# A change to a kernel

A Trainium2 kernel in raw Bass. Each change is traced through the code before it is run; then its result is given, and at the end why.

## The inputs

From the reference program:

~~~python
D_MODEL = 1024
BATCH = 1
SEQ = 512
DEPTH = 2
DEC_BATCH = 8
DEC_SEQ = 1
PAST_LEN = 4096
PAGE_SIZE = 128
N_MIXERS = 2
N_A_LAYERS = (DEPTH + 1) // 2
N_B_LAYERS = DEPTH // 2
D_CONV = D_MODEL
CONV_A_W = 3
D_RNN = D_MODEL
N_RG_BLOCKS = 8
RG_BLOCK = D_RNN // N_RG_BLOCKS
CONV_B_W = 4
RG_C = 8.0
N_GROUPS = 4
EXP_PER_GROUP = 8
N_EXPERTS = N_GROUPS * EXP_PER_GROUP
TOP_K = 2
D_EXPERT = 512
MOE_BLOCK = 128
ALPHA = (2.0 * DEPTH) ** 0.25
BETA = (8.0 * DEPTH) ** -0.25
LN_EPS = 1e-5
kernel_name = "hybrid_shortconv_rglru_hmoe_step"
~~~

The reference program's inputs, by name, type and shape:

~~~text
x_prompt: float32 [1, 512, 1024]
x_sample: float32 [8, 1, 1024]
state_conv_a: float32 [1, 8, 2, 1024]
state_conv_b: float32 [1, 8, 3, 1024]
state_h: float32 [1, 8, 1024]
a_w_in: float32 [1, 1024, 3072]
a_conv_w: float32 [1, 3, 1024]
a_w_out: float32 [1, 1024, 1024]
b_w_in: float32 [1, 1024, 2048]
b_conv_w: float32 [1, 4, 1024]
b_conv_b: float32 [1, 1024]
b_gate_a_w: float32 [1, 8, 128, 128]
b_gate_a_b: float32 [1, 1024]
b_gate_x_w: float32 [1, 8, 128, 128]
b_gate_x_b: float32 [1, 1024]
b_lambda: float32 [1, 1024]
b_w_out: float32 [1, 1024, 1024]
ln1_g: float32 [2, 1024]
ln1_b: float32 [2, 1024]
ln2_g: float32 [2, 1024]
ln2_b: float32 [2, 1024]
moe_w_group: float32 [2, 1024, 4]
moe_w_expert: float32 [2, 1024, 32]
moe_w_gate: float32 [2, 32, 1024, 512]
moe_w_up: float32 [2, 32, 1024, 512]
moe_w_down: float32 [2, 32, 512, 1024]
~~~

## The kernel

This version passes the check below. Parts that the changes do not touch are left out, as marked.

~~~python
from contextlib import ExitStack
import concourse.bass as bass
from concourse import mybir
F32 = mybir.dt.float32
BF16 = mybir.dt.bfloat16
I32 = mybir.dt.int32
ALU = mybir.AluOpType
ACT = mybir.ActivationFunctionType
AX = mybir.AxisListType.X
P = 128
D = 1024
KT = D // P
SEQ = 512
DEC = 8
T = SEQ + DEC
TT = 104
NT = T // TT
LAST = SEQ - (NT - 1) * TT
HALF = T // 2
DEPTH = 2
ALPHA = (2.0 * DEPTH) ** 0.25
LN_EPS = 1e-5
RG_C = 8.0
GELU_C = 0.7978845608028654
GELU_A = 0.044715
GROUPS = 4
EPG = 8
NE = GROUPS * EPG
TOPK = 2
FE = 512
FT = FE // P
FH = FE // 2
ROWS = 64
CAP = 48
OVER = T * TOPK // CAP
NBLK = NE + OVER
MAXQ = -(-T // CAP) - 1
RING = 9
SLOT = KT * FE
BIG = 1.0e30
NOROW = 4096
WA, WB = 3, 4
R_SA = 0
R_WA = R_SA + DEC * (WA - 1)
R_SB = R_WA + WA
R_H = R_SB + DEC * (WB - 1)
R_WB = R_H + DEC
R_BB = R_WB + WB
R_GA = R_BB + 1
R_GX = R_GA + 1
R_LAM = R_GX + 1
NROW = R_LAM + 1
U_IN = (KT, KT // 2 + 1)
U_OUT = 2
POS_IN = (0, U_IN[0] + U_OUT + 3 * NE)
POS_OUT = (POS_IN[0] + U_IN[0], POS_IN[1] + U_IN[1])
POS_EXP = (POS_OUT[0] + U_OUT, POS_OUT[1] + U_OUT)
UNROLL = 3
HEAD = UNROLL
FIRST_BANK = (0, 2, 4, 6, 0)
WARM = 12
TRIPS = (NE - HEAD - 1) // UNROLL
TAIL = range(HEAD + TRIPS * UNROLL, NE)
def ring_slot(pos):
    return pos % RING
def unit_dmas(pos):
    if pos == 0:
        return 1
    if pos < U_IN[0]:
        return 3
    return 2 if POS_IN[1] <= pos < POS_OUT[1] else 1
def load_target(pos):
    return sum(16 * unit_dmas(p) for p in range(pos % RING, pos + 1, RING))
def residual_target(q, i):
    return 16 * (i // 2 + 1) + (16 if q == 0 and i == NT - 1 else 0)
def z_buffers(q):
    return 2 if q % 2 == 0 else 4
def tiles_of(q, j):
    return len(range(j, NT, z_buffers(q)))
def x_out_target(q, i):
    n = z_buffers(q)
    return 16 * (tiles_of(q, i % n) * (q // 2) + i // n + 1) + (16 if q == 2 * DEPTH - 1 and i == NT - 1 else 0)
def rows_target(l, j, n):
    return 32 * (l * len(range(j, NE, UNROLL)) + n)
def build(nc, a, outs):
    y_prompt, y_sample, na_p, na_s, nb_p, nb_s, nh_p, nh_s = outs
    with ExitStack() as ctx:
        def sb(name, shape, dt=F32):
            return ctx.enter_context(nc.sbuf_tensor(name, shape, dt))
        def sem(name):
            return ctx.enter_context(nc.semaphore(name))
        def sems(name, n):
            return [sem(f"{name}{i}") for i in range(n)]
        x1_dram = [nc.dram_tensor(f"x1_{l}", [T, D], F32).ap() for l in range(DEPTH)]
        x2_dram = nc.dram_tensor("x2_0", [T, D], F32).ap()
        rows_dram = nc.dram_tensor("yrows", [NBLK * CAP, D], F32).ap()
        ring = sb("ring", [P, RING, SLOT])
        A = sb("A", [P, KT * T])
        Bt = sb("Bt", [P, KT * T])
        C = sb("C", [P, 6 * D])
        feat = sb("feat", [P, KT, NROW])
        wr = sb("wr", [P, KT, GROUPS + NE])
        ident = sb("ident", [P, P])
        conv0 = sb("conv0", [P, DEPTH, KT, DEC])
        spx = sb("spx", [P, 6, KT])
        new_cols = sb("new_cols", [P, KT, 20])
        before = sb("before", [TT, TT], BF16)
        ones = sb("ones", [TT, TT], BF16)
        iota = sb("iota", [TT, max(CAP, NBLK)])
        thr = sb("thr", [TT, MAXQ])
        tokid = sb("tokid", [TT, NT])
        rev = sb("rev", [TT, NE])
        ones_f = sb("ones_f", [TT, NE])
        unused = sb("unused", [TT, DEPTH])
        half_neg = sb("half_neg", [TT, 1])
        wts = sb("wts", [TT, TOPK * NT])
        slot_i = sb("slot_i", [TT, TOPK * NT], I32)
        idx = sb("idx", [CAP, NBLK], I32)
        cur = sb("cur", [CAP, 1], I32)
        over_i = sb("over_i", [1, OVER + 1], I32)
        stat = sb("stat", [TT, 2, 16])
        ps = ctx.enter_context(nc.psum_tensor("ps", [P, 8, 512], F32))
        xT = A[:, :].rearrange("p (k t) -> p k t", k=KT)
        hT = Bt[:, :].rearrange("p (k t) -> p k t", k=KT)
        xtok = C[:TT, 0:NT * D].rearrange("p (i d) -> p i d", i=NT)
        rowt = Bt[:NROW, 0:D]
        tmp = [C[:, i * T:(i + 1) * T] for i in range(9)]
        pad = C[:, 9 * T:10 * T + WB - 1]
        zero = Bt[:, 3 * D:4 * D]
        gain, shift = C[:TT, 0:D], C[:TT, D:2 * D]
        z_all = [C[:TT, (2 + i) * D:(3 + i) * D] for i in range(2)] + [Bt[:TT, i * D:(i + 1) * D] for i in range(2)]
        res = [C[:TT, (4 + i) * D:(5 + i) * D] for i in range(2)]
        r2 = [Bt[:TT, (2 + i) * D:(3 + i) * D] for i in range(2)]
        def zt(q, i):
            return z_all[i % z_buffers(q)]
        x1T = [A[:, i * 832:(i + 1) * 832].rearrange("p (k t) -> p k t", k=KT) for i in range(2)]
        new_rows = A[:20, 2048:2048 + D]
        rt = [0]
        def route(shape):
            n = 1
            for s in shape[1:]:
                n *= s
            v = Bt[:shape[0], rt[0]:rt[0] + n]
            rt[0] += n
            if len(shape) == 3:
                v = v.rearrange("p (a b) -> p a b", a=shape[1])
            if len(shape) == 4:
                v = v.rearrange("p (a b c) -> p a b c", a=shape[1], b=shape[2])
            return v
# ... lines 150 to 194 left out
        L = range(DEPTH)
# ... lines 196 to 267 left out
        def prompt_rows(i):
            return TT if i < NT - 1 else LAST
        def x_out(q, i):
            return x_outs[q % 2][i % z_buffers(q)]
        def all_out(engine, q):
            for j in range(z_buffers(q)):
                last = max(range(j, NT, z_buffers(q)))
                engine.wait_ge(x_out(q, j), x_out_target(q, last))
        def all_rows_out(engine, l):
            for j in range(UNROLL):
                engine.wait_ge(y_out[j], rows_target(l + 1, j, 0))
        block = ctx.enter_context(nc.Block())
        @block.sync
        def _(sp):
            def room(pos, off=0):
                if pos >= RING:
                    sp.wait_ge(freed, pos - RING + 1 + off)
            def expert(l, pos, e, off=0):
                for u, w in enumerate((gates, ups, downs)):
                    room(pos + u, off)
                    s = ring_slot(pos + u)
                    out = ring[:, s, :] if u < 2 else ring[:, s, :].rearrange("p (m n) -> p m n", m=FT)
                    sp.dma_start(out, w[l][e]).then_inc(loaded[s], 16)
            def input_unit0(c):
                for j in range(3):
                    out = ring[:, ring_slot(c), :KT * 3 * P].rearrange("p (k j q) -> p k j q", k=KT, j=3)
                    sp.dma_start(out[:, :, j, :], w_in0[:, :, j, c, :]).then_inc(loaded[ring_slot(c)], 16)
            def first_unit(j):
                out = ring[:, 0, :KT * 3 * P].rearrange("p (k j q) -> p k j q", k=KT, j=3)
                sp.dma_start(out[:, :, j, :], w_in0[:, :, j, 0, :]).then_inc(first_in[2 - j] if j else loaded[0], 16)
            def input_unit1(m):
                pos = POS_IN[1] + m
                room(pos)
                for j in range(2):
                    out = ring[:, ring_slot(pos), :].rearrange("p (k j q) -> p k j q", k=KT, j=2)
                    sp.dma_start(out[:, :, j, :], w_in1[:, :, j, m, :]).then_inc(loaded[ring_slot(pos)], 16)
            def prompt_in(i):
                sp.dma_start(xtok[:, i, :], a["x_prompt"][0, i * TT:(i + 1) * TT, :]).then_inc(x_in[i], 16)
# ... lines 306 to 311 left out
            for l in L:
# ... lines 313 to 315 left out
                else:
# ... lines 317 to 321 left out
                    room(pos)
                    for j, w in enumerate((w_ga, w_gx)):
                        out = ring[:, ring_slot(pos), j * D:(j + 1) * D].rearrange("p (n q) -> p n q", n=KT)
                        sp.dma_start(out, w).then_inc(loaded[ring_slot(pos)], 16)
# ... lines 326 to 342 left out
                with sp.If(n_over > 0):
                    sp.wait_ge(y_mm[l], NE)
                    with sp.Fori(0, n_over) as o:
                        sp.wait_ge(v_y[l], o + 1)
                        e = sp.value_load(over_i[0:1, bass.ds(o, 1)], min_val=0, max_val=NE - 1)
                        for u, w in enumerate((gates, ups, downs)):
                            out = ring[:, u, :] if u < 2 else ring[:, u, :].rearrange("p (m n) -> p m n", m=FT)
                            sp.dma_start(out, w[l][e]).then_inc(v_load[l], 16)
# ... lines 351 to 353 left out
        def _(pool):
            n = [0]
            def step(ins):
                n[0] += 1
                ins.then_inc(pool_c, 1)
                pool.wait_ge(pool_c, n[0])
# ... lines 360 to 378 left out
            def root(q, i):
                pool.wait_ge(var_ok, NT * q + i + 1)
                st = stat[:, i % 2, :]
                pool.tensor_tensor(st[:, 15:16], st[:, 14:15], half_neg[:, :], ALU.pow).then_inc(rstd_ok, 1)
            for l in L:
                for i in range(NT):
                    root(2 * l, i)
                all_out(pool, 2 * l)
                pool.wait_ge(state_out, 16 * (4, 8)[l])
                pool.wait_ge(logit_mm, NT * (l + 1))
                pool.wait_ge(idx_ok[l], 1)
                for e in range(NE):
                    if e >= UNROLL:
                        pool.wait_ge(t_mm[l], e - UNROLL + 1)
                    pool.indirect_dma_start(
                        out=xg[e % UNROLL][:CAP], out_offset=None, in_=x1_dram[l],
                        in_offset=bass.IndirectOffsetOnAxis(ap=idx[:, e:e + 1], axis=0),
                        bounds_check=T - 1, oob_is_err=False,
                    ).then_inc(gath[UNROLL * l + e % UNROLL], 16)
                pool.wait_ge(idx_ok[l], 2)
                n_over = pool.value_load(over_i[0:1, OVER:OVER + 1], min_val=0, max_val=OVER)
                with pool.If(n_over > 0):
                    pool.wait_ge(t_mm[l], NE)
                    with pool.Fori(0, n_over) as o:
                        pool.tensor_copy(cur[:, 0:1], idx[:, bass.ds(o + NE, 1)]).then_inc(v_cur[l], 1)
                        pool.wait_ge(v_cur[l], o * 2 + 1)
                        pool.tensor_tensor(unused[:, l:l + 1], half_neg[:, :], half_neg[:, :],
                                           ALU.mult).then_inc(v_cur[l], 1)
                        pool.indirect_dma_start(
                            out=xg[0][:CAP], out_offset=None, in_=x1_dram[l],
                            in_offset=bass.IndirectOffsetOnAxis(ap=cur[:, 0:1], axis=0),
                            bounds_check=T - 1, oob_is_err=False,
                        ).then_inc(v_gath[l], 16)
                        pool.wait_ge(v_y[l], o + 2)
                    pool.wait_ge(over_done[l], 1)
                pool.nop()
                all_rows_out(pool, l)
                q = 2 * l + 1
                for i in range(NT + 1):
                    if i < NT:
                        if i >= 2:
                            pool.wait_ge(z_done, NT * q + i - 1)
                        if i >= z_buffers(q):
                            pool.wait_ge(x_out(q, i), x_out_target(q, i - z_buffers(q)))
                            if l == 0:
                                pool.wait_ge(turned[1], i - z_buffers(q) + 1)
                        for k, r in enumerate((zt(q, i), r2[i % 2])):
                            c = k * NT + i
                            pool.indirect_dma_start(
                                out=r, out_offset=None, in_=rows_dram,
                                in_offset=bass.IndirectOffsetOnAxis(ap=slot_i[:, c:c + 1], axis=0),
                            ).then_inc(pick_in[2 * l + i % 2], 16)
                    if i >= 1:
                        root(q, i - 1)
        @block.tensor
        def _(pe):
            def product(bank, lhs, rhs, first=False):
                for k in range(KT):
                    mm = pe.matmul(bank, lhs(k), rhs(k), start=(k == 0), stop=(k == KT - 1))
                    if k == 0 and first:
                        mm.then_inc(freed, 1)
                return mm
            def first_turn(i):
                pe.wait_ge(x_in[i], 16 if i < NT - 1 else 32)
                if i == NT - 1:
                    pe.wait_ge(setup_dve, 1)
                    pe.wait_ge(setup_act, 1)
                turn_tile(xtok[:, i, :], FIRST_BANK[i], 0, i).then_inc(setup_mm, 1)
            def turn_tile(x, bank0, q, i):
                xv = x.rearrange("r (p k) -> r k p", k=KT)
                for k in range(KT):
                    mm = pe.transpose(ps[:, bank0 + k // 4, (k % 4) * TT:(k % 4 + 1) * TT], xv[:, k, :],
                                      ident[:TT, :TT])
                return mm
            def warm(n):
                for _ in range(n):
                    pe.matmul(ps[:, 3, :P], ident[:, :], ident[:, :], start=True, stop=True)
            def conv_product(c, j, n, hf, first=False):
                s = ring_slot(c)
                return product(ps[:, 2 * (n % 4) + hf, :HALF],
                               lambda k: ring[:, s, (k * 3 + j) * P:(k * 3 + j + 1) * P],
                               lambda k: xT[:, k, hf * HALF:(hf + 1) * HALF], first=first)
            pe.wait_ge(consts, 1)
            warm(2 * WARM)
            for i in (0, 2, 1, 3, 4):
                first_turn(i)
            pe.wait_ge(setup_dve, NT)
            pe.wait_ge(setup_act, NT)
            pe.wait_ge(first_in[1], 16)
            conv_product(0, 1, 0, 0)
            conv_product(0, 1, 0, 1).then_inc(mm_in[0], 1)
            pe.wait_ge(first_in[0], 16)
            conv_product(0, 2, 1, 0)
            conv_product(0, 2, 1, 1).then_inc(mm_in[0], 1)
            pe.wait_ge(row_in, 16 * 9)
            for r in range(KT):
                mm = pe.transpose(ps[:, 7, r * NROW:(r + 1) * NROW], rowt[:, r * P:(r + 1) * P],
                                  ident[:NROW, :NROW])
            mm.then_inc(setup_mm, 1)
            pe.wait_ge(loaded[0], load_target(0))
            conv_product(0, 0, 2, 0)
            conv_product(0, 0, 2, 1).then_inc(mm_in[0], 1)
            pe.wait_ge(setup_dve, NT + 1)
            for c in range(1, KT):
                s = ring_slot(c)
                pe.wait_ge(loaded[s], load_target(c))
                for jj, j in enumerate((1, 2, 0)):
                    n = 3 * c + jj
                    if n >= 4:
                        pe.wait_ge((ev_a[0], ev_b[0], h_done[0])[(n - 4) % 3], (n - 4) // 3 + 1)
                    conv_product(c, j, n, 0, first=(jj == 0))
                    conv_product(c, j, n, 1).then_inc(mm_in[0], 1)
            def input_product(c, jj, hf):
                pos = POS_IN[1] + c // 2
                s = ring_slot(pos)
                pe.wait_ge(loaded[s], load_target(pos))
                col = (1 - jj) * 2 * P + (c % 2) * P
                return product(ps[:, 2 * jj + hf, :HALF],
                               lambda k: ring[:, s, k * FE + col:k * FE + col + P],
                               lambda k: xT[:, k, hf * HALF:(hf + 1) * HALF],
                               first=(c % 2 == 0 and jj == 0 and hf == 0))
            EARLY = KT - 2
            def out_part(l, i, lo, hi, first=False):
                ends = []
                for nh in range(2):
                    s = ring_slot(POS_OUT[l] + nh)
                    if i == 0:
                        pe.wait_ge(loaded[s], load_target(POS_OUT[l] + nh))
                    for k in range(lo, hi):
                        mm = pe.matmul(ps[:TT, 2 * (i % 2) + nh, :], hT[:, k, i * TT:(i + 1) * TT],
                                       ring[:, s, k * 512:(k + 1) * 512], start=(k == 0), stop=(k == KT - 1))
                        if first and nh == 0 and k == lo:
                            mm.then_inc(freed, 1)
                    ends.append(mm)
                return ends
            for l in L:
                if l == 1:
                    def rg_gates(c):
                        s = ring_slot(POS_IN[1] + KT // 2)
                        pe.wait_ge(xc_done, c + 1)
                        if c == 0:
                            pe.wait_ge(loaded[s], load_target(POS_IN[1] + KT // 2))
                        else:
                            pe.wait_ge(sig_ok, 2 * c)
                        for g in range(2):
                            for hf in range(2):
                                mm = pe.matmul(ps[:, 4 + 2 * g + hf, :HALF],
                                               ring[:, s, g * D + c * P:g * D + (c + 1) * P],
                                               tmp[6 + c % 2][:, hf * HALF:(hf + 1) * HALF],
                                               start=True, stop=True)
                                if c == KT - 1 and g == 0 and hf == 0:
                                    mm.then_inc(freed, 1)
                            mm.then_inc(mm_gate, 1)
                    pe.wait_ge(turned_sb[1], NT)
                    for c in range(KT):
                        for jj in range(2):
                            if c >= 1:
                                pe.wait_ge((ev_a[1], ev_b[1])[jj], c)
                                input_product(c, jj, 0)
                            input_product(c, jj, 1).then_inc(mm_in[1], 1)
                        if c >= 1:
                            rg_gates(c - 1)
                pe.wait_ge(h_done[l], KT - 1 if l == 0 else EARLY)
                if l == 1:
                    pe.wait_ge(ev_a[1], KT)
# ... lines 544 to 550 left out
                def turn(i):
                    pe.wait_ge(x_done, NT * q + i + 1)
                    if i >= 1:
                        pe.wait_ge(turned_sb[q], i)
                    turn_tile(zt(q, i), 4, q, i).then_inc(turned[q], 1)
                def logits(i):
                    pe.wait_ge(turned_sb[q], i + 1)
                    for k in range(KT):
                        mm = pe.matmul(ps[:TT, 6, i * (GROUPS + NE):(i + 1) * (GROUPS + NE)],
                                       x1T[i % 2][:, k, :], wr[:, k, :], start=(k == 0), stop=(k == KT - 1))
                    mm.then_inc(logit_mm, 1)
# ... lines 562 to 599 left out
                def overflow_rows():
                    pe.wait_ge(hot_ok, 2 * l + 2)
                    for c in range(TOPK * NT):
                        mm = pe.matmul(ps[:CAP, 5, :OVER], rowover[:, c, :], blkhot[:, c, :],
                                       start=(c == 0), stop=(c == TOPK * NT - 1))
                    mm.then_inc(idx_mm, 1)
                def turn_rows(x, done, free=False):
                    xv = x.rearrange("r (p k) -> r k p", k=KT)
                    for k in range(KT):
                        mm = pe.transpose(ps[:, 0, k * ROWS:(k + 1) * ROWS], xv[:, k, :], ident[:ROWS, :ROWS])
                        if free and k == 0:
                            mm.then_inc(freed, 1)
                    mm.then_inc(done, 1)
                def project(u, slot, free):
                    for k in range(KT):
                        for hf in range(2):
                            col = k * FE + hf * FH
                            mm = pe.matmul(ps[hf * ROWS:(hf + 1) * ROWS, 1, u * FH:(u + 1) * FH],
                                           xgT[:, k, :], ring[:, slot, col:col + FH],
                                           start=(k == 0), stop=(k == KT - 1))
                            if free and (k, hf) in ((0, 0), (KT - 1, 1)):
                                mm.then_inc(freed, 1)
                    return mm
                def turn_hidden(done, free=False):
                    for c in range(2):
                        mm = pe.transpose(ps[:, 4, c * P:(c + 1) * P], h[:, c * P:(c + 1) * P], ident[:, :])
                        if free and c == 0:
                            mm.then_inc(freed, 1)
                    mm.then_inc(done, 1)
                def down(slot, done):
                    for m in range(FT):
                        at = (m % 2) * P + (m // 2) * ROWS
                        for nh in range(2):
                            mm = pe.matmul(ps[nh * ROWS:(nh + 1) * ROWS, 2, :], hidT[:, at:at + ROWS],
                                           ring[:, slot, m * D + nh * 512:m * D + (nh + 1) * 512],
                                           start=(m == 0), stop=(m == FT - 1))
                    mm.then_inc(done, 1)
                def expert(e, e0, trip=0, more=True, first=False):
# ... lines 638 to 640 left out
                    pe.wait_ge(loaded[slots[0]], load_target(pos) + trip * 16)
                    project(0, slots[0], True)
                    pe.wait_ge(loaded[slots[1]], load_target(pos + 1) + trip * 16)
                    b = (e0 + 1) % UNROLL
                    if more:
                        pe.wait_ge(gath[UNROLL * l + b], 16 * ((e0 + 1) // UNROLL + 1) + trip * 16)
                    project(1, slots[1], False).then_inc(gu_mm[l], 1)
                    if more:
                        turn_rows(xg[b], t_mm[l], True)
                    if first:
                        overflow_rows()
                    pe.wait_ge(hid_ok[l], e + 1)
                    turn_hidden(h_mm[l], not more)
                    pe.wait_ge(loaded[slots[2]], load_target(pos + 2) + trip * 16)
                    pe.wait_ge(h_sb[l], e + 1)
                    pe.wait_ge(y_act[l], e)
                    down(slots[2], y_mm[l])
                warm(WARM)
                pe.wait_ge(gath[UNROLL * l], 16)
                turn_rows(xg[0], t_mm[l])
                for e in range(HEAD):
                    expert(e, e, first=(e == 0))
                with pe.Fori(0, TRIPS) as i:
                    for j in range(UNROLL):
                        expert(i * UNROLL + (HEAD + j), HEAD + j, i)
                for e in TAIL:
                    expert(e, e, more=(e < NE - 1))
                pe.wait_ge(idx_ok[l], 2)
                n_over = pe.value_load(over_i[0:1, OVER:OVER + 1], min_val=0, max_val=OVER)
                with pe.If(n_over > 0):
                    pe.wait_ge(y_act[l], NE)
                    pe.matmul(ps[:ROWS, 1, :ROWS], ident[:, :ROWS], ident[:, :ROWS], start=True,
                              stop=True).then_inc(v_y[l], 1)
                    with pe.Fori(0, n_over) as o:
                        pe.wait_ge(v_gath[l], o * 16 + 16)
                        pe.matmul(ps[:ROWS, 1, :ROWS], ident[:, :ROWS], ident[:, :ROWS], start=True, stop=True)
                        turn_rows(xg[0], v_tmm[l])
                        pe.wait_ge(v_tsb[l], o + 1)
                        pe.wait_ge(v_load[l], o * 48 + 48)
                        project(0, 0, False)
                        project(1, 1, False).then_inc(v_gu[l], 1)
                        pe.wait_ge(v_hid[l], o + 1)
                        turn_hidden(v_hmm[l])
                        pe.wait_ge(v_hsb[l], o + 1)
                        down(2, v_y[l])
                        pe.wait_ge(v_ya[l], o + 1)
                pe.nop()
                if l == 0:
                    for i in range(NT):
                        pe.wait_ge(x_done, NT + i + 1)
                        if i >= 1:
                            pe.wait_ge(turned_sb[1], i)
                        turn_tile(zt(1, i), 4, 1, i).then_inc(turned[1], 1)
                        if i in (2, 3):
                            pe.wait_ge(turned_sb[1], 3)
                            pe.wait_ge(y_act[0], NE)
                            input_product(0, i - 2, 0)
        @block.scalar
        def _(act):
            n = [0]
            def step(ins):
                n[0] += 1
                ins.then_inc(act_c, 1)
                act.wait_ge(act_c, n[0])
            def rows_in(r, k, src):
                act.dma_start(rowt[r:r + k, :], src).then_inc(row_in, 16)
            for i in (2, 3):
                act.dma_start(xtok[:, i, :], a["x_prompt"][0, i * TT:(i + 1) * TT, :]).then_inc(x_in[i], 16)
            act.dma_start(xtok[LAST:TT, NT - 1, :], a["x_sample"][:, 0, :]).then_inc(x_in[NT - 1], 16)
            rows_in(R_SA, DEC * 2, a["state_conv_a"][0].rearrange("b w d -> (b w) d"))
            rows_in(R_WA, WA, a["a_conv_w"][0])
            rows_in(R_SB, DEC * 3, a["state_conv_b"][0].rearrange("b w d -> (b w) d"))
            rows_in(R_H, DEC, a["state_h"][0])
            rows_in(R_WB, WB, a["b_conv_w"][0])
            for r, name in ((R_BB, "b_conv_b"), (R_GA, "b_gate_a_b"), (R_GX, "b_gate_x_b"), (R_LAM, "b_lambda")):
                rows_in(r, 1, a[name])
            def router_weights(l):
                for name, lo, hi in (("moe_w_group", 0, GROUPS), ("moe_w_expert", GROUPS, GROUPS + NE)):
                    act.dma_start(wr[:, :, lo:hi],
                                  a[name][l].rearrange("(p k) g -> p k g", k=KT)).then_inc(wr_in, 16)
            for n_, i in enumerate((0, 2, 1, 3, 4)):
                act.wait_ge(setup_mm, n_ + 1)
                act.activation(xT[:, 4:8, i * TT:(i + 1) * TT],
                               ps[:, FIRST_BANK[i] + 1, :4 * TT].rearrange("p (k t) -> p k t", k=4),
                               ACT.Copy).then_inc(setup_act, 1)
            router_weights(0)
            act.wait_ge(lam_ok, 1)
            act.activation(spx[:, 2, :], spx[:, 1, :], ACT.Exp, scale=-1.0).then_inc(lam_ok, 1)
            def halves(v):
                return v.rearrange("p (a b) -> p a b", a=2)
            def banks(pair):
                return ps[:, 2 * pair:2 * pair + 2, :HALF]
            for c in range(KT):
                act.wait_ge(mm_in[0], 3 * c + 1)
                if c >= 2:
                    act.wait_ge(ev_b[0], c - 1)
                act.activation(halves(tmp[c % 2]), banks((3 * c) % 4), ACT.Copy).then_inc(ev_a[0], 1)
                if c == 1:
                    act.wait_ge(zero_ok, 1)
                    for i in range(NE * CAP, NBLK * CAP, P):
                        n = min(P, NBLK * CAP - i)
                        act.dma_start(rows_dram[i:i + n, :], zero[:n]).then_inc(zero_out, 16)
            for l in L:
                if l == 1:
                    def recurrence_gates(c):
                        act.wait_ge(mm_gate, 2 * c + 1)
                        if c >= 1:
                            act.wait_ge(h_done[1], c)
                        act.activation(halves(tmp[2]), banks(2), ACT.Sigmoid,
                                       bias=feat[:, c, R_GA:R_GA + 1]).then_inc(sig_ok, 1)
                        act.wait_ge(mm_gate, 2 * c + 2)
                        act.activation(halves(tmp[3]), banks(3), ACT.Sigmoid,
                                       bias=feat[:, c, R_GX:R_GX + 1]).then_inc(sig_ok, 1)
                        act.wait_ge(sig_ok, 2 * c + 2)
                        act.activation(tmp[4], tmp[2], ACT.Exp, scale=spx[:, 0, c:c + 1]).then_inc(decay_ok, 1)
                        act.activation(tmp[5], tmp[2], ACT.Tanh, scale=spx[:, 0, c:c + 1]).then_inc(decay_ok, 1)
                        act.wait_ge(gelu_in, c + 1)
                        act.activation(tmp[8], tmp[8], ACT.Tanh, scale=GELU_C).then_inc(gelu_ok, 1)
                        act.wait_ge(sq_in, c + 1)
                        act.activation(tmp[2], tmp[2], ACT.Sqrt).then_inc(sq_ok, 1)
                    act.wait_ge(lam_ok, 3)
                    for c in range(KT):
                        act.wait_ge(mm_in[1], 2 * c + 1)
                        act.wait_ge(xc_done, c) if c >= 1 else act.wait_ge(pad_ok, 2)
                        act.activation(pad[:, WB - 1:].rearrange("p (a b) -> p a b", a=2), banks(0),
                                       ACT.Copy).then_inc(ev_a[1], 1)
                        act.wait_ge(mm_in[1], 2 * c + 2)
                        if c >= 2:
                            act.wait_ge(h_done[1], c - 1)
                        act.activation(halves(tmp[c % 2]), banks(1), ACT.Copy).then_inc(ev_b[1], 1)
                        if c >= 1:
                            recurrence_gates(c - 1)
                    recurrence_gates(KT - 1)
                def norm_loads(q):
                    g, b = (a["ln1_g"], a["ln1_b"]) if q % 2 == 0 else (a["ln2_g"], a["ln2_b"])
                    act.dma_start(gain, g[q // 2:q // 2 + 1, :].broadcast_to([TT, D])).then_inc(par_in, 16)
                    act.dma_start(shift, b[q // 2:q // 2 + 1, :].broadcast_to([TT, D])).then_inc(par_in, 16)
                def residual(q, i):
                    if i >= 2:
                        act.wait_ge(z_done, NT * q + i - 1)
                    n = prompt_rows(i)
                    if q == 0:
                        act.dma_start(res[i % 2][:n], a["x_prompt"][0, i * TT:i * TT + n, :]).then_inc(res_in[2 * q + i % 2], 16)
                        if n < TT:
                            act.dma_start(res[i % 2][n:], a["x_sample"][:, 0, :]).then_inc(res_in[2 * q + i % 2], 16)
                    else:
                        src = (None, x1_dram[0], x2_dram, x1_dram[1])[q]
                        act.dma_start(res[i % 2], src[i * TT:(i + 1) * TT, :]).then_inc(res_in[2 * q + i % 2], 16)
                q = 2 * l
                act.wait_ge(h_done[l], KT)
                if l == 1:
                    all_out(act, 1)
                norm_loads(q)
                residual(q, 0)
                residual(q, 1)
                act.wait_ge(st_mm, l + 1)
                n_new = (10, 20)[l]
                act.activation(new_rows[:n_new].rearrange("r (a b) -> r a b", a=2), ps[:n_new, 6:8, :],
                               ACT.Copy).then_inc(st_sb, 1)
                act.wait_ge(st_sb, l + 1)
                if l == 0:
                    act.dma_start(na_p[0, 0], new_rows[0:2]).then_inc(state_out, 16)
                    act.dma_start(na_s[0, :, 1, :], new_rows[2:10]).then_inc(state_out, 16)
                else:
                    act.dma_start(nb_p[0, 0], new_rows[0:3]).then_inc(state_out, 16)
                    act.dma_start(nb_s[0, :, 2, :], new_rows[3:11]).then_inc(state_out, 16)
                    act.dma_start(nh_p[0], new_rows[11:12]).then_inc(state_out, 16)
                    act.dma_start(nh_s[0], new_rows[12:20]).then_inc(state_out, 16)
                for i in range(NT):
                    act.wait_ge(x_done, NT * q + i + 1)
                    act.dma_start(x1_dram[l][i * TT:(i + 1) * TT, :], zt(q, i)).then_inc(x_out(q, i), 16)
                    act.wait_ge(turned[q], i + 1)
                    if i >= 2:
                        act.wait_ge(logit_mm, NT * l + i - 1)
                    act.activation(x1T[i % 2].rearrange("p (a k) t -> p a (k t)", a=2), ps[:, 4:6, :4 * TT],
                                   ACT.Copy).then_inc(turned_sb[q], 1)
                    if i + 2 < NT:
                        residual(q, i + 2)
                q = 2 * l + 1
                all_out(act, 2 * l)
                norm_loads(q)
                residual(q, 0)
                residual(q, 1)
                if l == 0:
                    act.wait_ge(logit_mm, NT)
                    router_weights(1)
                act.wait_ge(gsh_ok, l + 1)
                act.activation(gex, gsh, ACT.Exp).then_inc(gex_ok, 1)
                act.wait_ge(d_ok, l + 1)
                act.activation(s5[:, 8, :], s5[:, 7, :], ACT.Exp).then_inc(e_ok, 1)
                def rows_to_dram(row, rows, done):
                    for nh in range(2):
                        act.dma_start(rows_dram[bass.ds(row, CAP), nh * 512:(nh + 1) * 512],
                                      rows[nh * ROWS:nh * ROWS + CAP, :]).then_inc(done, 16)
                def expert(e, e0, trip=0):
                    act.wait_ge(gu_mm[l], e + 1)
                    act.wait_ge(hid_ok[l], e)
                    act.activation(gated, ps[:, 1, :FH], ACT.Silu).then_inc(silu_ok[l], 1)
                    act.wait_ge(y_mm[l], e + 1)
                    j = e0 % UNROLL
                    if e0 >= UNROLL:
                        act.wait_ge(y_out[j], rows_target(l, j, e0 // UNROLL) + trip * 32)
                    act.activation(yo[j], ps[:, 2, :], ACT.Copy).then_inc(y_act[l], 1)
                    act.wait_ge(y_act[l], e + 1)
                    rows_to_dram(e * CAP, yo[j], y_out[j])
                for e in range(HEAD):
                    expert(e, e)
                with act.Fori(0, TRIPS) as i:
                    for j in range(UNROLL):
                        expert(i * UNROLL + (HEAD + j), HEAD + j, i)
                for e in TAIL:
                    expert(e, e)
                act.wait_ge(idx_ok[l], 2)
                n_over = act.value_load(over_i[0:1, OVER:OVER + 1], min_val=0, max_val=OVER)
                with act.If(n_over > 0):
                    all_rows_out(act, l)
                    with act.Fori(0, n_over) as o:
                        act.wait_ge(v_gu[l], o + 1)
                        act.activation(gated, ps[:, 1, :FH], ACT.Silu).then_inc(v_silu[l], 1)
                        act.wait_ge(v_y[l], o + 2)
                        act.activation(yo[0], ps[:, 2, :], ACT.Copy).then_inc(v_ya[l], 1)
                        act.wait_ge(v_ya[l], o + 1)
                        rows_to_dram(o * CAP + NE * CAP, yo[0], v_out[l])
                        act.wait_ge(v_out[l], o * 32 + 32)
                act.nop()
                def scale(i):
                    act.wait_ge(res_in[2 * q + i % 2], residual_target(q, i))
                    act.activation(res[i % 2], res[i % 2], ACT.Copy, scale=ALPHA).then_inc(scaled, 1)
                scale(0)
                scale(1)
                residual(q, 2)
                for t in range(NT):
                    if t + 3 < NT:
                        residual(q, t + 3)
                    if t + 2 < NT:
                        scale(t + 2)
                    act.wait_ge(x_done, NT * q + t + 1)
                    rows = prompt_rows(t)
                    if l == 0:
                        act.dma_start(x2_dram[t * TT:(t + 1) * TT, :], zt(q, t)).then_inc(x_out(q, t), 16)
                        act.wait_ge(turned[1], t + 1)
                        act.activation(xT[:, :, t * TT:(t + 1) * TT],
                                       ps[:, 4:6, :4 * TT].rearrange("p a (k t) -> p a k t", k=4),
                                       ACT.Copy).then_inc(turned_sb[1], 1)
                    else:
                        act.dma_start(y_prompt[0, t * TT:t * TT + rows, :], zt(q, t)[:rows]).then_inc(x_out(q, t), 16)
                        if rows < TT:
                            act.dma_start(y_sample[:, 0, :], zt(q, t)[rows:]).then_inc(x_out(q, t), 16)
            all_out(act, 2 * DEPTH - 1)
            act.wait_ge(state_out, 16 * 8)
        @block.vector
        def _(dve):
            n = [0]
            def step(ins):
                n[0] += 1
                ins.then_inc(dve_c, 1)
                dve.wait_ge(dve_c, n[0])
            def tsc(out, x, s1, op, s2=None, op1=None):
                return dve.tensor_scalar(out, x, s1, s2, op, op1) if op1 else dve.tensor_scalar(out, x, s1, None, op)
            tt, stt = dve.tensor_tensor, dve.scalar_tensor_tensor
            for n_, i in enumerate((0, 2, 1, 3, 4)):
                dve.wait_ge(setup_mm, n_ + 1)
                dve.tensor_copy(xT[:, 0:4, i * TT:(i + 1) * TT],
                                ps[:, FIRST_BANK[i], :4 * TT].rearrange("p (k t) -> p k t", k=4)).then_inc(setup_dve, 1)
            dve.wait_ge(setup_mm, NT + 1)
            dve.tensor_copy(feat[:, :, :], ps[:, 7, :KT * NROW].rearrange("p (c r) -> p c r", c=KT)
                            ).then_inc(setup_dve, 1)
            dve.wait_ge(setup_dve, NT + 1)
            lam = feat[:, :, R_LAM]
            step(tsc(spx[:, 3, :], lam, -1.0, ALU.mult))
            tt(spx[:, 1, :], spx[:, 3, :], lam, ALU.max).then_inc(lam_ok, 1)
            dve.wait_ge(lam_ok, 2)
            u, s, s2, y = spx[:, 2, :], spx[:, 4, :], spx[:, 5, :], spx[:, 0, :]
            step(tsc(s2, u, 2.0, ALU.add))
            step(dve.reciprocal(s, s2))
            step(tt(s, s, u, ALU.mult))
            step(tt(s2, s, s, ALU.mult))
            step(tsc(y, s2, 1.0 / 17, ALU.mult))
            for k in range(7, 0, -1):
                step(stt(y, y, 1.0 / (2 * k + 1), s2, ALU.add, ALU.mult))
            step(stt(y, y, 1.0, s, ALU.add, ALU.mult))
            step(tsc(s, spx[:, 3, :], 0.0, ALU.max))
            step(stt(y, y, 2.0, s, ALU.mult, ALU.add))
            tsc(y, y, -RG_C, ALU.mult).then_inc(lam_ok, 1)
            def state_taps(l, r_state, r_w, taps):
                out = conv0[:, l, :, :]
                for w in range(taps):
                    st = feat[:, :, r_state + w:r_state + DEC * taps:taps]
                    wv = feat[:, :, r_w + w:r_w + w + 1].broadcast_to([P, KT, DEC])
                    t = out if w == 0 else tmp[4][:, :KT * DEC].rearrange("p (c s) -> p c s", c=KT)
                    step(tt(t, st, wv, ALU.mult))
                    if w:
                        step(tt(out, out, t, ALU.add))
                if l == 1:
                    bv = feat[:, :, R_BB:R_BB + 1].broadcast_to([P, KT, DEC])
                    step(tt(out, out, bv, ALU.add))
            state_taps(0, R_SA, R_WA, WA - 1)
            state_taps(1, R_SB, R_WB, WB - 1)
            dve.memset(pad[:, :WA - 1], 0.0).then_inc(pad_ok, 1)
            dve.wait_ge(pad_ok, 1)
            def halves(v):
                return v.rearrange("p (a b) -> p a b", a=2)
            def banks(pair):
                return ps[:, 2 * pair:2 * pair + 2, :HALF]
            def tap(r, c):
                return feat[:, c, r:r + 1]
            for c in range(KT):
                dve.wait_ge(mm_in[0], 3 * c + 2)
                dve.wait_ge(ev_a[0], c + 1)
                u = pad[:, WA - 1:WA - 1 + T]
                tt(halves(u), banks((3 * c + 1) % 4), halves(tmp[c % 2]), ALU.mult).then_inc(ev_b[0], 1)
                dve.wait_ge(ev_b[0], c + 1)
                dve.tensor_copy(new_cols[:, c, :10], pad[:, SEQ:SEQ + 10])
                step(tsc(tmp[2][:, :SEQ], pad[:, :SEQ], tap(R_WA, c), ALU.mult))
                dve.tensor_copy(tmp[2][:, SEQ:], conv0[:, 0, c, :])
                step(stt(tmp[2][:, :SEQ], pad[:, 1:SEQ + 1], tap(R_WA + 1, c), tmp[2][:, :SEQ], ALU.mult, ALU.add))
                step(stt(tmp[3], u, tap(R_WA + 2, c), tmp[2], ALU.mult, ALU.add))
                dve.wait_ge(mm_in[0], 3 * c + 3)
                if c * T + T > 3 * D:
                    dve.wait_ge(zero_out, 16 * -(-OVER * CAP // P))
                tt(halves(hT[:, c, :]), banks((3 * c + 2) % 4), halves(tmp[3]), ALU.mult).then_inc(h_done[0], 1)
            def stats(q, i):
                z, st = zt(q, i), stat[:, i % 2, :]
                dve.wait_ge(z_done, NT * q + i + 1)
                dve.bn_stats(st[:, 0:6], z[:, :512])
                step(dve.bn_stats(st[:, 6:12], z[:, 512:]))
                step(dve.bn_aggr(st[:, 12:14], st[:, 0:12]))
                tsc(st[:, 14:15], st[:, 13:14], LN_EPS, ALU.add).then_inc(var_ok, 1)
            def affine(q, i):
                z, st = zt(q, i), stat[:, i % 2, :]
                if i == 0:
                    dve.wait_ge(par_in, 32 * (q + 1))
                step(stt(z, z, st[:, 12:13], gain, ALU.subtract, ALU.mult))
                dve.wait_ge(rstd_ok, NT * q + i + 1)
                stt(z, z, st[:, 15:16], shift, ALU.mult, ALU.add).then_inc(x_done, 1)
            for l in L:
                if l == 1:
                    R, I, DEC_A, TH, G1 = tmp[2], tmp[3], tmp[4], tmp[5], tmp[8]
                    dve.wait_ge(turned[1], NT)
                    all_out(dve, 1)
                    dve.memset(pad[:, :WB - 1], 0.0).then_inc(pad_ok, 1)
                    def conv(c):
                        x = tmp[6 + c % 2]
                        dve.wait_ge(ev_a[1], c + 1)
                        if c >= 2:
                            dve.wait_ge(h_done[1], c - 1)
                        dve.tensor_copy(new_cols[:, c, :11], pad[:, SEQ:SEQ + 11])
                        step(tsc(G1[:, :SEQ], pad[:, :SEQ], tap(R_WB, c), ALU.mult, tap(R_BB, c), ALU.add))
                        step(stt(G1[:, :SEQ], pad[:, 1:SEQ + 1], tap(R_WB + 1, c), G1[:, :SEQ], ALU.mult, ALU.add))
                        dve.tensor_copy(G1[:, SEQ:], conv0[:, 1, c, :])
                        step(stt(G1[:, :SEQ], pad[:, 2:SEQ + 2], tap(R_WB + 2, c), G1[:, :SEQ], ALU.mult, ALU.add))
                        stt(x, pad[:, WB - 1:], tap(R_WB + 3, c), G1, ALU.mult, ALU.add).then_inc(xc_done, 1)
                        dve.wait_ge(xc_done, c + 1)
# ... lines 994 to 1021 left out
                for i in range(NT):
# ... lines 1023 to 1026 left out
                    dve.wait_ge(out_mm, NT * l + i + 1)
                    stt(zt(q, i).rearrange("r (a b) -> r a b", a=2), res[i % 2].rearrange("r (a b) -> r a b", a=2),
                        ALPHA, ps[:TT, 2 * (i % 2):2 * (i % 2) + 2, :], ALU.mult, ALU.add).then_inc(z_done, 1)
                    stats(q, i)
# ... lines 1031 to 1036 left out
                def v5(k):
                    return s5[:, k, :]
                def v10(k):
                    return s10[:, k, :]
                def over(v, n_):
                    return v.unsqueeze(2).broadcast_to([TT, NT, n_])
                def over10(v, n_):
                    return v.unsqueeze(2).broadcast_to([TT, TOPK * NT, n_])
                def ranks(n_):
                    return rev[:, NE - n_:].unsqueeze(1).broadcast_to([TT, NT, n_])
                def by_expert(v):
                    return v.rearrange("p k i e -> p (k i) e")
# ... lines 1049 to 1123 left out
                def turned_rows(done, ready, v):
                    dve.wait_ge(done, v)
                    dve.tensor_copy(xgT, ps[:, 0, :KT * ROWS].rearrange("p (k t) -> p k t", k=KT)).then_inc(ready, 1)
                def hidden(ready):
                    tt(h, gated, ps[:, 1, FH:2 * FH], ALU.mult).then_inc(ready, 1)
                def turned_hidden(ready):
                    dve.tensor_copy(hidT, ps[:, 4, :FT * ROWS]).then_inc(ready, 1)
                def expert(e, more=True):
                    dve.wait_ge(silu_ok[l], e + 1)
                    hidden(hid_ok[l])
                    if more:
                        turned_rows(t_mm[l], t_sb[l], e + 2)
                    dve.wait_ge(h_mm[l], e + 1)
                    dve.wait_ge(y_mm[l], e)
                    turned_hidden(h_sb[l])
# ... lines 1139 to 1160 left out
                for i in range(NT + 1):
                    if i < NT:
                        z = zt(q, i)
                        dve.wait_ge(pick_in[2 * l + i % 2], 32 * (i // 2 + 1))
                        dve.wait_ge(scaled, NT * l + i + 1)
# ... lines 1166 to 1170 left out
_OUTS = [(1, SEQ, D), (DEC, 1, D), (1, 1, WA - 1, D), (1, DEC, WA - 1, D), (1, 1, WB - 1, D),
         (1, DEC, WB - 1, D), (1, 1, D), (1, DEC, D)]
def kernel(**inputs):
# ... lines 1174 to 1178 left out
    for name in inputs:
        x = np.ascontiguousarray(inputs[name])
        arrays[f"in_{name}"] = x
        args[name] = nc.dram_tensor(f"in_{name}", x.shape, mybir.dt.from_np(x.dtype), kind="ExternalInput").ap()
    outs = [nc.dram_tensor(f"out_{i}", list(s), F32, kind="ExternalOutput").ap() for i, s in enumerate(_OUTS)]
# ... lines 1184 to 1187 left out
~~~

## The check

Each version is built for the chip and then run in the instruction-level simulator with its race detector on. The run must end, and the outputs must be finite and agree with the reference within bounds. A version can fail by a data race, a semaphore race, a deadlock, NaN or inf, wrong values, a read of memory that it has not written, or a refusal by the build. The simulator fills memory that was never written with NaN and refuses most reads of bytes that still belong to an earlier tile.

## Change 1, to the kernel above

~~~diff
--- before.py
+++ after.py
@@ -58,6 +58,7 @@
 UNROLL = 3
 HEAD = UNROLL
 FIRST_BANK = (0, 2, 4, 6, 0)
+FIRST_ORDER = (0, 2, 1, 3, 4)
 WARM = 12
 TRIPS = (NE - HEAD - 1) // UNROLL
 TAIL = range(HEAD + TRIPS * UNROLL, NE)
@@ -460,7 +461,7 @@
                                lambda k: xT[:, k, hf * HALF:(hf + 1) * HALF], first=first)
             pe.wait_ge(consts, 1)
             warm(2 * WARM)
-            for i in (0, 2, 1, 3, 4):
+            for i in FIRST_ORDER:
                 first_turn(i)
             pe.wait_ge(setup_dve, NT)
             pe.wait_ge(setup_act, NT)
@@ -718,7 +719,7 @@
                 for name, lo, hi in (("moe_w_group", 0, GROUPS), ("moe_w_expert", GROUPS, GROUPS + NE)):
                     act.dma_start(wr[:, :, lo:hi],
                                   a[name][l].rearrange("(p k) g -> p k g", k=KT)).then_inc(wr_in, 16)
-            for n_, i in enumerate((0, 2, 1, 3, 4)):
+            for n_, i in enumerate(FIRST_ORDER):
                 act.wait_ge(setup_mm, n_ + 1)
                 act.activation(xT[:, 4:8, i * TT:(i + 1) * TT],
                                ps[:, FIRST_BANK[i] + 1, :4 * TT].rearrange("p (k t) -> p k t", k=4),
@@ -863,6 +864,7 @@
                         rows_to_dram(o * CAP + NE * CAP, yo[0], v_out[l])
                         act.wait_ge(v_out[l], o * 32 + 32)
                 act.nop()
+                act.activation(zt(0,0), zt(0,0), ACT.Square, accum_out=stat[:, 0, 0:1])
                 def scale(i):
                     act.wait_ge(res_in[2 * q + i % 2], residual_target(q, i))
                     act.activation(res[i % 2], res[i % 2], ACT.Copy, scale=ALPHA).then_inc(scaled, 1)
@@ -898,7 +900,7 @@
             def tsc(out, x, s1, op, s2=None, op1=None):
                 return dve.tensor_scalar(out, x, s1, s2, op, op1) if op1 else dve.tensor_scalar(out, x, s1, None, op)
             tt, stt = dve.tensor_tensor, dve.scalar_tensor_tensor
-            for n_, i in enumerate((0, 2, 1, 3, 4)):
+            for n_, i in enumerate(FIRST_ORDER):
                 dve.wait_ge(setup_mm, n_ + 1)
                 dve.tensor_copy(xT[:, 0:4, i * TT:(i + 1) * TT],
                                 ps[:, FIRST_BANK[i], :4 * TT].rearrange("p (k t) -> p k t", k=4)).then_inc(setup_dve, 1)
~~~

### Trace

1. The hunks in order:
   - New constant `FIRST_ORDER = (0, 2, 1, 3, 4)`.
   - The tensor loop over `first_turn(i)` takes it. This touches banks `FIRST_BANK[i]` and `setup_mm`.
   - The scalar copy loop takes it. This touches `xT[:, 4:8]` and `setup_act`.
   - After `act.nop()` in each layer, ACT gains a Square of `zt(0,0)` in place, with accumulator output `stat[:, 0, 0:1]`. It has no wait and no increment.
   - The vector copy loop takes `FIRST_ORDER`. This touches `xT[:, 0:4]` and `setup_dve`.

2. Can the renaming change an order? The tuple has the same five values as each replaced literal. The name is at module level, before `build`, and nothing printed rebinds it. On all three engines trip n_=1 still handles tile 2, waits `setup_mm` >= 2 and reads banks 4 and 5. Trip 4 still handles tile 4 in banks 0 and 1. These three hunks are neutral.

3. Is the new instruction legal? `zt(0,0)` is `z_all[0 % 2]` = `C[:TT, 2*D:3*D]`, fp32 [104, 1024] in SBUF. `stat[:, 0, 0:1]` is [104, 1], fp32, SBUF. The Trainium skill (ScalarE: Activation LUTs) gives ACTIVATE an accumulator output and lists Square. The partitions match, so no refusal is visible here.

4. Which bytes are alive at that point? For layer 0, q is already 1 and `z_buffers(1)` is 4, so `zt(1,0)` = `z_all[0]`, the same `C[:104, 2048:3072]`. Tile 4 of q=1 uses it again. For layer 1, q=3 gives the same mapping.

5. Are the earlier users of `z_all[0]` finished? In q=0, tiles 0, 2 and 4 used it. ACT waited `x_done` >= 5 and `turned[0]` >= 5, so the final DVE write and the PE transpose are done. `all_out(act, 2 * l)` waited for its store to x1_dram. Backwards the access is covered, and the slice had been written by `affine`, so it is not unwritten memory. Whether buffers in the omitted lines also lie over this slice cannot be told.

6. `stat[:, 0, 0:1]` backwards: DVE's `bn_stats` and `bn_aggr` for tile 4 of q=2l precede `x_done`, which ACT waited for. Forwards, DVE's `stats(q, 0)` follows its wait `scaled` >= NT*l+1. That increment comes from `scale(0)`, behind the Square on the strict-FIFO ACT queue. The pool root reads columns 14 and 13 is read by DVE, neither being column 0. The accumulator column is not where the trouble looks strongest.

7. What writes `z_all[0]` next? Pool, at q=1, i=0: `pool.indirect_dma_start(out=r, ...)` with r = `zt(q, i)`, incrementing `pick_in[0]`. The guards `i >= 2` and `i >= z_buffers(q)` are both false at i=0. Directly ahead of it stand `pool.nop()`, the overflow branch and `all_rows_out(pool, l)`.

8. Does `all_rows_out` order the Square before that gather? It waits `y_out[j]` >= `rows_target(1, j, 0)`: 32*11=352 for j=0, 352 for j=1, 32*10=320 for j=2. Those counts come from DMAs issued in `rows_to_dram`. TRIPS is (32-3-1)//3 = 9, TAIL is experts 30 and 31, and expert 31's two stores on `y_out[1]` complete the last count. ACT issues them before the `idx_ok` wait, `value_load`, the If, the nop and the Square. The increments therefore prove that ACT reached expert 31's stores, and say nothing of the Square after them.

9. Could the overflow branch supply the missing order? With n_over = 0 it is skipped on both engines. With n_over > 0, `pool.wait_ge(over_done[l], 1)` is there, its increment in unseen lines. On ACT's side the printed overflow body ends at `v_out[l]`, also before the Square. Nothing after the Square signals Pool before the gather: `scaled` is waited on by DVE, and `z_done` is needed by Pool only from i=2.

10. So ACT's read and write of `C[:104, 2048:3072]` and the gather's write to it have no edge in either direction. If the gather lands first, the Square squares gathered rows and z becomes wrong. If the Square ends first, values survive, but the pair stays unordered. The same pair recurs in layer 1 with `rows_target(2, j, 0)` = 704, 704, 640.

11. Weighing: the loop hunks are inert and the operands legal. Timing may often let the Square finish within the last stores' latency of about 2 µs, so wrong values are only possible. The unordered access to `z_all[0]` holds on every schedule, and the race detector should meet it first. The forecast is a data race between ACT's Square and Pool's gather.

Verdict before the run: it fails with a data race (chance of passing: 5 in 100).

### Result

The version failed with a data race.

~~~text
RaceCondition: Single-core race (core 0)
WRITE(C) without proper synchronization with prior op WRITE(C) which is Activation instruction #194, but this WRITE is only synchronized with Activation instructions through #191. The current op is SDMA packets on SWDGE queue 0 (qPoolDynamic) engines 0,1,2,3,4,5,6,7,8,9,10,11,12 (#32 on engine 0).
Prior Instruction I-3737 : ACT Activation out=[dt.float32@C_set+2048:[[6144, 104], [1, 1024]], dt.float32@stat_set:[[32, 104], [1, 1]]] in=[dt.float32@C_set+2048:[[6144, 104], [1, 1024]], 0, 1, 0] func=ActivationFunctionType.Square 
Current Instruction I-606 :  PL DMACopy out=[dt.float32@C_set+2048:[[6144, 104], [1, 1024]]] in=[dt.float32@yrows_set:[[1024, 2544], [1, 1024]], dt.int32@slot_i_set:[[10, 104], [1, 1]], R[Pool_last_index_604]] queue=qPoolDynamic mode=Copy oob_is_err=True cce_op=AluOpType.bypass single_packet=False ant_dge_precooked=False  update:S[pick_in0_0]+=16
~~~

## Trying a fix

Step 8 found this: the prior op, Activation #194, is the Square; the current op, I-606, is Pool's gather into C+2048 with `pick_in0_0`, synchronized only through #191. Pool needs an ACT completion behind the Square: `scale(0)`'s increment of `scaled` supplies it in both layers.

~~~diff
--- before.py
+++ after.py
@@ -415,4 +415,5 @@
                 pool.nop()
                 all_rows_out(pool, l)
+                pool.wait_ge(scaled, NT * l + 1)
                 q = 2 * l + 1
                 for i in range(NT + 1):
~~~

`scaled` reaches NT*l+1, 1 then 6, only when `scale(0)` finishes behind the Square, so the gather follows it. `scale(0)` needs residual loads that ACT issued before the experts, and nothing from this gather, so no deadlock is visible. Later increments of `scaled` follow the counted one. The `stat` column is already ordered through DVE's wait. Some risk remains in left-out lines, chiefly in layer 1, which the first run never reached. Chance of passing: 92 in 100.

The patched version passed the check.

The run confirms that a wait on `scaled` orders the gather behind the Square in both layers; the patched version was not run on a chip. The patch cures the fault and keeps the Square and the renaming. It also holds the gather behind `scale(0)` and its residual load, which the fault did not call for. The try's "already ordered" for the `stat` column, like the forward half of step 6, rests on left-out lines around `stats`.

## Why change 1 failed

The deciding rule comes from the code and the message: a wait orders only what precedes its increment. Before the change, ACT's store of this slice to `x1_dram` came ahead of the gather, and Pool's own `all_out(pool, 2 * l)` waited for it.

The chip's engines run independently, and unsynchronised access to one memory is a real hazard (Trainium skill, the architecture page). A late Square could read gathered rows and overwrite them with squares.

The trace in hindsight. The forecast was right, by the reported cause. Step 8 decided it, and its recount holds; step 7 named the very gather in the message. Step 2 is wrong on one point: only ACT and DVE wait for `setup_mm` and read the banks (ACT bank 5 and DVE bank 4 for tile 2), while the tensor loop writes banks 4 and 5 and increments `setup_mm`. Its conclusion that the renaming is inert stands.

The failing run confirms step 10 in one direction: no edge leads from the Square to the gather. Step 6 had already named the increment that the repair uses, `scaled` from `scale(0)`; step 9 noted that DVE waits for it, and the patched version makes Pool wait for it too. In step 9 the overflow branch rested partly on the unseen increment of `over_done`, and step 5 left open what unseen views share the slice; the message needs neither. The failure was reported in layer 0, so the repeat in layer 1 and the possible wrong values were not shown.

To carry over. When an instruction is added on one engine, find the next access to the same bytes by another engine (a write, and also a read where the new instruction writes), and check whether the increment that engine waits for, directly or through other waits, comes only after the new instruction has finished. A count raised by earlier stores does not cover what the engine issues later.
